# A change to a kernel

A Trainium2 kernel in Tile for eight cores. Each change is traced through the code before it is run; then its result is given, and at the end why.

## The inputs

From the reference program:

~~~python
D_MODEL = 1024
BATCH = 1
SEQ = 256
DEPTH = 1
MEM_LEN = 256
MEM_HEADS = 4
MEM_HEAD_DIM = D_MODEL // MEM_HEADS
A_HEADS = 8
A_HEAD_DIM = 64
A_WIDTH = A_HEADS * A_HEAD_DIM
MOBA_BLOCK = 256
MOBA_TOPK = 3
B_HEADS = 4
B_QK_DIM = 64
B_V_DIM = 2 * B_QK_DIM
B_QK_WIDTH = B_HEADS * 2 * B_QK_DIM
B_WIDTH = B_HEADS * B_V_DIM
MIX_WIDTH = A_WIDTH + B_WIDTH
IN_WIDTH = 3 * A_WIDTH + 2 * B_QK_WIDTH + B_WIDTH
IN_SPLITS = [A_WIDTH, 2 * A_WIDTH, 3 * A_WIDTH, 3 * A_WIDTH + B_QK_WIDTH, 3 * A_WIDTH + 2 * B_QK_WIDTH]
N_ATT_HEADS = A_HEADS + B_HEADS
REL_BUCKETS = 32
REL_MAX_DIST = 128
D_FF = -(-8 * D_MODEL // (3 * 256)) * 256
Q_BLOCK = 128
EPS = 1e-6
NEG_INF = -1e30
kernel_name = "hybrid_moba_diffattn_parallel_heads"
_drawn_inputs = setup_float32
def setup_float32(seed: int = 0) -> dict:
    key = jax.random.key(0)
    ks = jax.random.split(key, 24)
    f32 = jnp.float32
    def w(k, shape, fan_in):
        return jax.random.normal(k, shape, f32) * (fan_in ** -0.5)
    def gain(k, shape):
        return 1.0 + 0.02 * jax.random.normal(k, shape, f32)
    return {
        "x": jax.random.normal(ks[0], (BATCH, SEQ, D_MODEL), f32),
        "mem": jax.random.normal(ks[1], (BATCH, MEM_LEN, D_MODEL), f32),
        "mix_norm_g": gain(ks[2], (DEPTH, D_MODEL)),
        "w_in": w(ks[3], (DEPTH, D_MODEL, IN_WIDTH), D_MODEL),
        "moba_out_g": gain(ks[4], (DEPTH, A_WIDTH)),
        "diff_lambda": 0.1 * jax.random.normal(ks[5], (DEPTH, 4, B_QK_DIM), f32),
        "diff_subln_g": gain(ks[6], (DEPTH, B_V_DIM)),
        "w_out": w(ks[7], (DEPTH, MIX_WIDTH, D_MODEL), MIX_WIDTH),
        "rel_bias_table": 0.5 * jax.random.normal(ks[8], (REL_BUCKETS, N_ATT_HEADS), f32),
        "cross_norm_g": gain(ks[9], (DEPTH, D_MODEL)),
        "mem_norm_g": gain(ks[10], (DEPTH, D_MODEL)),
        "w_cq": w(ks[11], (DEPTH, D_MODEL, MEM_HEADS * MEM_HEAD_DIM), D_MODEL),
        "w_ck": w(ks[12], (DEPTH, D_MODEL, MEM_HEADS * MEM_HEAD_DIM), D_MODEL),
        "w_cv": w(ks[13], (DEPTH, D_MODEL, MEM_HEADS * MEM_HEAD_DIM), D_MODEL),
        "w_co": w(ks[14], (DEPTH, MEM_HEADS * MEM_HEAD_DIM, D_MODEL), MEM_HEADS * MEM_HEAD_DIM),
        "ffn_norm_g": gain(ks[15], (DEPTH, D_MODEL)),
        "w_gate": w(ks[16], (DEPTH, D_MODEL, D_FF), D_MODEL),
        "w_up": w(ks[17], (DEPTH, D_MODEL, D_FF), D_MODEL),
        "w_down": w(ks[18], (DEPTH, D_FF, D_MODEL), D_FF),
        "final_norm_g": gain(ks[19], (D_MODEL,)),
    }
def setup_float32(seed=0):
    import zlib
    import numpy as np
    out = dict(_drawn_inputs(seed))
    spreads = {}
    factors = {'moba_out_g': 5.146,
     'diff_subln_g': 5.799,
     'cross_norm_g': 8.0,
     'mem_norm_g': 8.0,
     'ffn_norm_g': 4.955,
     'final_norm_g': 2.853}
    for name, (base, spread) in spreads.items():
        noise = np.random.default_rng([zlib.crc32(name.encode()), seed]).standard_normal(out[name].shape)
        drawn = base * np.exp(spread * noise) if base else spread * noise
        out[name] = __import__('jax').numpy.asarray(drawn.astype(out[name].dtype))
    for name, factor in factors.items():
        out[name] = (out[name] * factor).astype(out[name].dtype)
    return out
def setup_inputs():
    return {k: jnp.asarray(v).astype(jnp.bfloat16) for k, v in setup_float32(0).items()}
~~~

## The kernel

This version passes the check below.

~~~python
import math
import ml_dtypes
import numpy as np
import concourse.bass as bass
from concourse import mybir
BF = mybir.dt.bfloat16
HF = mybir.dt.float16
F32 = mybir.dt.float32
Alu = mybir.AluOpType
Act = mybir.ActivationFunctionType
AX = mybir.AxisListType
ENG = mybir.EngineType
GROUPS = [list(range(8))]
ALL = ("core_a", "core_b", "hbm")
EPS = 1e-6
NEG = -1e30
LAMBDA_INIT = 0.8 - 0.6 * math.exp(0.0)
BUCKET_STARTS = list(range(17)) + [19, 21, 24, 27, 31, 35, 40, 46, 52, 59, 67, 77, 87, 99, 113]
FF = [(0, 128), (128, 128), (256, 96)]
def input_shard_spec():
    return {
        "w_in": (None, None, "hbm"),
        "moba_out_g": (None, ("core_a", "core_b")),
        "w_out": (None, None, ALL),
        "w_cq": (None, None, ("core_a", "core_b")),
        "w_ck": (None, None, ("core_a", "core_b")),
        "w_cv": (None, None, ("core_a", "core_b")),
        "w_co": (None, None, ALL),
        "cross_norm_g": (None, ALL),
        "ffn_norm_g": (None, ALL),
        "w_gate": (None, None, ALL),
        "w_up": (None, None, ALL),
        "w_down": (None, ALL, None),
    }
def _bucket_onehot():
    oh = np.zeros((33, 512), np.float32)
    for j in range(512):
        d = 255 - j
        if d < 0:
            oh[32, j] = 1.0
        else:
            oh[max(b for b, s in enumerate(BUCKET_STARTS) if d >= s), j] = 1.0
    return oh.astype(ml_dtypes.bfloat16)
def _identities():
    eye = np.eye(128, dtype=np.float32)
    return np.concatenate([eye, eye[::-1]], axis=1).astype(ml_dtypes.bfloat16)
def _row_group_ones():
    key = np.arange(128) // 4
    return (key[:, None] == key[None, :]).astype(np.float32)
def kernel(tc, ins, outs):
    nc = tc.nc
    c_ident = nc.inline_tensor(_identities(), name="c_ident")
    c_onehot = nc.inline_tensor(_bucket_onehot(), name="c_onehot")
    c_rows = nc.inline_tensor(_row_group_ones(), name="c_rows")
    w_in = ins["w_in"][0].rearrange("(k p) n -> p k n", p=128)
    def kpn(name):
        return ins[name][0].rearrange("(k p) n -> p k n", p=128)
    with (
        tc.sbuf_pool(name="sb", bufs=1) as sb,
        tc.psum_pool(name="ps", bufs=1) as ps,
    ):
        def tl(shape, dt, name):
            return sb.tile(shape, dt, name=name)
        def psf(name):
            return ps.tile([128, 512], F32, name=name, tag="mm", bufs=5)
        def psb(name, dt=HF):
            return ps.tile([128, 1024], dt, name=name, tag="tr", bufs=2)
        all1 = [tl([128, 8, 130], HF, f"all1{t}") for t in range(2)]
        all2 = tl([128, 8, 128], HF, "all2")
        sa2 = tl([128, 8, 2], F32, "sa2")
        all3 = [tl([128, 8, 128], HF, f"all3{j}") for j in range(2)]
        all4 = [tl([128, 8, 130], HF, f"all4{t}") for t in range(2)]
        red = tl([128, 8, 256], BF, "red")
        fin = tl([128, 8, 256], BF, "fin")
        shared = [*all1, all2, sa2, *all3, *all4, red, fin]
        with (
            tc.collective(replica_groups=GROUPS, sems=12, shared_outs=[a[:] for a in shared]) as cc,
            tc.manual_schedule(engines={ENG.PE, ENG.DVE, ENG.Activation, ENG.SP, ENG.Pool}),
            nc.allow_low_precision("row statistics travel as fp16 shares"),
        ):
            body(tc, nc, cc, sb, ps, tl, psf, psb, ins, outs, c_ident, c_onehot, c_rows, w_in, kpn,
                 all1, all2, sa2, all3, all4, red, fin)
def body(tc, nc, cc, sb, ps, tl, psf, psb, ins, outs, c_ident, c_onehot, c_rows, w_in, kpn,
         all1, all2, sa2, all3, all4, red, fin):
    sem_no = iter(range(12))
    def gather(dst, src, rearrange=None, sizes=None):
        sem = cc.sems[next(sem_no)]
        if rearrange is None:
            inc = cc.remote_dma_broadcast_einops(dst, src, remote_sem=sem, repeat="R p f -> S p R f")
        else:
            inc = cc.remote_dma_broadcast_einops(dst, src, remote_sem=sem, rearrange=rearrange, **({"sizes": sizes} if sizes else {}))
        cc.wait_inc(sem, inc, acquire=[dst])
    def after(inst, *others):
        for o in others:
            tc.add_manual_dep(inst.ins, o.ins.name,
                              mybir.DependencyInfo(mybir.DependencyClass.Sync, mybir.DependencyReason.DATA),
                              reason="keep this load behind the exchange")
    warm = tl([128, 512], BF, "warm")
    nc.vector.memset(warm[:], 0.0)
    tabt = tl([33, 12], BF, "tabt")
    nc.vector.memset(tabt[32:33, :], NEG)
    mh = tl([128, 2], F32, "mh")
    nc.vector.memset(mh[:], -0.5)
    epst = tl([128, 1], F32, "epst")
    nc.vector.memset(epst[:], EPS)
    scr = tl([128, 4], F32, "scr")
    def preload(func, i):
        nc.scalar.activation(scr[:, i:i + 1], epst[:], func)
    wup = ps.tile([128, 512], F32, name="wup", tag="wup", bufs=1)
    def warmup(n, cols=512):
        for i in range(n):
            nc.tensor.matmul(wup[:, 0:cols], warm[:, 0:128], warm[:, 0:cols], start=True, stop=True)
    xt = [tl([128, 1024], BF, f"xt{t}") for t in range(2)]
    idj = tl([128, 256], BF, "idj")
    ident, flip = idj[:, 0:128], idj[:, 128:256]
    onehot = tl([33, 512], BF, "onehot")
    grA = tl([8, 128], BF, "grA")
    nc.sync.dma_start(out=xt[0][:], in_=ins["x"][0, 0:128, :])
    nc.scalar.dma_start(out=idj[:], in_=c_ident[:, :])
    nc.scalar.dma_start(out=tabt[0:32, :], in_=ins["rel_bias_table"][:, :])
    nc.scalar.dma_start(out=xt[1][:], in_=ins["x"][0, 128:256, :])
    nc.scalar.dma_start(out=onehot[:], in_=c_onehot[:, :])
    preload(Act.Exp, 0)
    nc.gpsimd.dma_start(out=grA[:], in_=ins["mix_norm_g"][0].rearrange("(k p) -> k p", p=128))
    grB = tl([12, 128], BF, "grB")
    lamb = tl([128, 256], BF, "lamb")
    nc.gpsimd.dma_start(out=grB[4:12, :], in_=ins["mem_norm_g"][0].rearrange("(k p) -> k p", p=128))
    nc.gpsimd.dma_start(out=lamb[:], in_=ins["diff_lambda"].rearrange("o a b -> o (a b)").broadcast_to([128, 256]))
    nc.gpsimd.dma_start(out=grB[0:1, :], in_=ins["cross_norm_g"][:, :])
    nc.gpsimd.dma_start(out=grB[1:2, :], in_=ins["moba_out_g"][:, :])
    nc.gpsimd.dma_start(out=grB[2:3, :], in_=ins["diff_subln_g"][:, :])
    nc.gpsimd.dma_start(out=grB[3:4, :], in_=ins["ffn_norm_g"][:, :])
    pid_s = nc.sync.partition_id()
    pair_s = pid_s // 2
    wq, wk, wv = (tl([128, 8, 128], BF, n) for n in ("wq", "wk", "wv"))
    nc.sync.dma_start(out=wq[:], in_=w_in[:, :, bass.ds(pair_s * 128, 128)])
    nc.sync.dma_start(out=wk[:], in_=w_in[:, :, bass.ds(pair_s * 128 + 512, 128)])
    pid_v = nc.vector.partition_id()
    half_v = pid_v % 2
    pid_p = nc.tensor.partition_id()
    ones_h = tl([128, 128], HF, "ones_h")
    nc.vector.memset(ones_h[:], 1.0)
    zer = tl([128, 8], F32, "zer")
    nc.vector.memset(zer[:], 0.0)
    pay4 = [tl([128, 130], HF, f"pay4{t}") for t in range(2)]
    pay1 = [tl([128, 130], HF, f"pay1{t}") for t in range(2)]
    for t in range(2):
        nc.vector.memset(pay4[t][:, 129:130], 0.0)
        nc.vector.memset(pay1[t][:, 129:130], 0.0)
    kinds = tl([128, 2], F32, "kinds")
    nc.vector.memset(kinds[:, 0:1], 0.0)
    nc.vector.memset(kinds[:, 1:2], 1.0)
    kind = tl([128, 1], F32, "kind")
    nc.vector.tensor_copy(kind[:], kinds[:, bass.ds(half_v, 1)])
    mhk = tl([128, 1], F32, "mhk")
    nc.vector.tensor_scalar(mhk[:], kind[:], -0.5, None, op0=Alu.mult)
    nkind = tl([128, 1], F32, "nkind")
    nc.vector.tensor_scalar(nkind[:], kind[:], -1.0, 1.0, op0=Alu.mult, op1=Alu.add)
    def mean_of_shares(out, sa, name, eps=EPS):
        n = sa.shape[1]
        j8 = tl([128, n], F32, name)
        nc.vector.scalar_tensor_tensor(j8[:], sa, eps / n, zer[:, 0:n], op0=Alu.add, op1=Alu.add, accum_out=out)
    def two_norms(out, ss, name):
        v = tl([128, 2], F32, name)
        nc.vector.tensor_scalar(v[:, 0:1], ss[:, 0:1], EPS, None, op0=Alu.add)
        nc.vector.scalar_tensor_tensor(v[:, 1:2], ss[:, 1:2], EPS, ss[:, 2:3], op0=Alu.add, op1=Alu.add)
        nc.gpsimd.tensor_tensor(out, v[:], mh[:], op=Alu.pow)
    warmup(3)
    junk = tl([128, 1024], BF, "junk")
    junkv = tl([128, 512], F32, "junkv")
    ss1 = tl([128, 3], F32, "ss1")
    r1 = tl([128, 2], F32, "r1")
    nc.scalar.activation(junk[:], xt[0][:], Act.Square, scale=1.0 / 32, accum_out=ss1[:, 0:1])
    tabx = tl([33, 2, 4, 2], BF, "tabx")
    nc.vector.tensor_copy(tabx[:, :, :, 0], tabt[:, 0:8].rearrange("b (p m) -> b m p", m=2))
    nc.vector.tensor_copy(tabx[:, :, :, 1], tabt[:, 8:12].unsqueeze(1).broadcast_to([33, 2, 4]))
    tabs = tl([33, 2], BF, "tabs")
    nc.vector.tensor_copy(tabs[:].unsqueeze(2), tabx[:].rearrange("b m p k -> b m (p k)")[:, :, bass.ds(pid_v, 1)])
    def raw_transposes(src, tps, t):
        for k in range(8):
            nc.tensor.transpose(tps[k // 4][:, (k % 4) * 256 + t * 128:(k % 4) * 256 + (t + 1) * 128],
                                src[t][:, k * 128:(k + 1) * 128], ident)
    def evac_scaled(dst, tps, g, parts):
        for eng, kk, a, b in parts:
            v_ = tps[kk][:, a * 256:b * 256].rearrange("p (k q) -> p k q", q=256)
            if eng == "v":
                nc.vector.tensor_tensor(dst[:, kk * 4 + a:kk * 4 + b, :], v_,
                                        g[:, kk * 4 + a:kk * 4 + b].unsqueeze(2).broadcast_to([128, b - a, 256]), op=Alu.mult)
            else:
                for k in range(a, b):
                    nc.scalar.activation(dst[:, kk * 4 + k, :], tps[kk][:, k * 256:(k + 1) * 256], Act.Copy,
                                         scale=g[:, kk * 4 + k:kk * 4 + k + 1])
    xT = tl([128, 8, 256], HF, "xT")
    tps = [psb(f"xtp{kk}", BF) for kk in range(2)]
    raw_transposes(xt, tps, 0)
    bps = [psf(f"bps{i}") for i in range(2)]
    for i in range(2):
        nc.tensor.matmul(bps[i][0:2, 0:256], tabs[:], onehot[:, i * 256:(i + 1) * 256], start=True, stop=True)
    gpa = psf("gpa")
    nc.tensor.matmul(gpa[:, 0:8], grA[:], ident[0:8, 0:8], start=True, stop=True)
    raw_transposes(xt, tps, 1)
    brow = tl([2, 512], BF, "brow")
    nc.vector.tensor_copy(brow[:, 0:256], bps[0][0:2, 0:256])
    nc.scalar.copy(brow[:, 256:512], bps[1][0:2, 0:256])
    nc.vector.scalar_tensor_tensor(junkv[:], xt[1][:, 0:512], 1.0 / 1024, xt[1][:, 0:512], op0=Alu.mult, op1=Alu.mult, accum_out=ss1[:, 1:2])
    nc.scalar.activation(junk[:, 0:512], xt[1][:, 512:1024], Act.Square, scale=1.0 / 32, accum_out=ss1[:, 2:3])
    gA = tl([128, 8], F32, "gA")
    nc.vector.tensor_copy(gA[:], gpa[:, 0:8])
    lprod = tl([128, 2, 64], F32, "lprod")
    lv = lamb[:].rearrange("p (a b d) -> p a b d", a=2, b=2)
    nc.gpsimd.tensor_tensor(lprod[:], lv[:, :, 0, :], lv[:, :, 1, :], op=Alu.mult)
    two_norms(r1[:], ss1, "v_r1")
    evac_scaled(xT, tps, gA, [("v", 0, 0, 4), ("a", 1, 0, 4)])
    bias = [tl([128, 256], BF, f"bias{m}") for m in range(2)]
    for m in range(2):
        b0 = brow[m:m + 1, 0:384]
        nc.sync.dma_start(out=bias[m][:], in_=bass.AP(b0.tensor, b0.offset, [list(b0.ap[0]), [1, 128], [1, 256]]))
    nc.sync.dma_start(out=wv[:], in_=w_in[:, :, bass.ds(pair_s * 128 + 1024, 128)])
    wo = tl([128, 8, 128], BF, "wo")
    nc.sync.dma_start(out=wo[:], in_=kpn("w_out"))
    memt = [tl([128, 1024], BF, f"memt{t}") for t in range(2)]
    for t in range(2):
        nc.sync.dma_start(out=memt[t][:], in_=ins["mem"][0, t * 128:(t + 1) * 128, :])
    wck = tl([128, 8, 256], BF, "wck")
    nc.sync.dma_start(out=wck[:], in_=kpn("w_ck"))
    wcq = tl([128, 8, 256], BF, "wcq")
    nc.sync.dma_start(out=wcq[:, 0:4, :], in_=kpn("w_cq")[:, 0:4, :])
    r1dg = tl([128, 2, 128], HF, "r1dg")
    for t in range(2):
        nc.vector.tensor_scalar(r1dg[:, t, :], ident, r1[:, t:t + 1], None, op0=Alu.mult)
    lsum = tl([128, 2], F32, "lsum")
    nc.vector.reduce_sum(lsum[:], lprod[:], axis=AX.X)
    ident_h = tl([128, 128], HF, "ident_h")
    nc.vector.tensor_copy(ident_h[:], ident)
    warmup(3)
    p_q = psf("p_q")
    for k in range(8):
        nc.tensor.matmul(p_q[:, 0:256], wq[:, k, :], xT[:, k, :], start=(k == 0), stop=(k == 7))
    r1p = psf("r1p")
    nc.tensor.matmul(r1p[:, 0:256], ones_h[:], r1dg[:].rearrange("p t q -> p (t q)"), start=True, stop=True)
    r1b = tl([128, 256], F32, "r1b")
    nc.scalar.copy(r1b[:], r1p[:, 0:256])
    mixer = tl([128, 2, 2, 128], HF, "mixer")
    nc.gpsimd.tensor_copy(mixer[:, 0, 0, :], ident)
    nc.scalar.activation(mixer[:, 0, 1, :], ident, Act.Copy, scale=kind[:])
    lexp = tl([128, 2], F32, "lexp")
    nc.scalar.activation(lexp[:], lsum[:], Act.Exp)
    p_k = psf("p_k")
    for k in range(8):
        nc.tensor.matmul(p_k[:, 0:256], wk[:, k, :], xT[:, k, :], start=(k == 0), stop=(k == 7))
    gpb = psf("gpb")
    nc.tensor.matmul(gpb[:, 0:12], grB[:], ident[0:12, 0:12], start=True, stop=True)
    qT = tl([128, 256], HF, "qT")
    nc.vector.scalar_tensor_tensor(qT[:], p_q[:, 0:256], 0.125, r1b[:], op0=Alu.mult, op1=Alu.mult)
    kT = tl([128, 256], HF, "kT")
    nc.vector.tensor_tensor(kT[:], p_k[:, 0:256], r1b[:], op=Alu.mult)
    gB = tl([128, 12], F32, "gB")
    nc.vector.tensor_copy(gB[:], gpb[:, 0:12])
    g_cross, g_ffn, g_mem = gB[:, 0:1], gB[:, 3:4], gB[:, 4:12]
    nlam = tl([128, 1], F32, "nlam")
    nc.vector.scalar_tensor_tensor(nlam[:], lexp[:, 1:2], LAMBDA_INIT, lexp[:, 0:1], op0=Alu.subtract, op1=Alu.subtract)
    mix = tl([128, 2], F32, "mix")
    nc.vector.tensor_scalar(mix[:, 0:1], nlam[:], kind[:], None, op0=Alu.mult)
    nc.vector.tensor_scalar(mix[:, 1:2], nlam[:], kind[:], nkind[:], op0=Alu.mult, op1=Alu.add)
    for i in range(2):
        nc.scalar.activation(mixer[:, 1, i, :], ident, Act.Copy, scale=mix[:, i:i + 1])
    g_head = tl([128, 1], F32, "g_head")
    g_sub = tl([128, 1], F32, "g_sub")
    nc.gpsimd.tensor_scalar(g_sub[:], gB[:, 2:3], 1.0 - LAMBDA_INIT, kind[:], op0=Alu.mult, op1=Alu.mult)
    nc.gpsimd.tensor_scalar(g_head[:], gB[:, 1:2], nkind[:], g_sub[:], op0=Alu.mult, op1=Alu.add)
    units = [(m, t) for t in range(2) for m in range(2)]
    nmx = tl([128, 4], F32, "nmx")
    sm = tl([128, 4], F32, "sm")
    rs = tl([128, 4], F32, "rs")
    pr = tl([128, 4, 256], HF, "pr")
    dgs = tl([128, 4, 256], HF, "dgs")
    S = [psf(f"S{m}{t}") for m, t in units]
    for t in range(2):
        n = (t + 1) * 128
        for m in range(2):
            nc.tensor.matmul(S[2 * t + m][:, 0:n], qT[m * 64:(m + 1) * 64, t * 128:(t + 1) * 128], kT[m * 64:(m + 1) * 64, 0:n],
                             start=True, stop=False)
        for m in range(2):
            nc.tensor.matmul(S[2 * t + m][:, 0:n], flip, bias[m][:, 256 - n:256], start=False, stop=True)
    v = tl([128, 2, 128], HF, "v")
    p_v = psf("p_v")
    for t in range(2):
        for k in range(8):
            nc.tensor.matmul(p_v[:, t * 128:(t + 1) * 128], xT[:, k, t * 128:(t + 1) * 128], wv[:, k, :], start=(k == 0), stop=(k == 7))
    def softmax_rows(i, n):
        nc.vector.tensor_reduce(nmx[:, i:i + 1], S[i][:, 0:n], axis=AX.X, op=Alu.max, negate=True)
        nc.scalar.activation(pr[:, i, 0:n], S[i][:, 0:n], Act.Exp, bias=nmx[:, i:i + 1], accum_out=sm[:, i:i + 1])
    def mixers(t):
        nc.vector.reciprocal(rs[:, 2 * t:2 * t + 2], sm[:, 2 * t:2 * t + 2])
        for m in range(2):
            nc.vector.tensor_scalar(dgs[:, 2 * t + m, :], mixer[:, m, :, :].rearrange("p a b -> p (a b)"), rs[:, 2 * t + m:2 * t + m + 1], None, op0=Alu.mult)
    T = []
    def transposed(t):
        tT = psf(f"tT{t}")
        for kb in range(t + 1):
            for m in range(2):
                nc.tensor.matmul(tT[:, kb * 256:(kb + 1) * 256], pr[:, 2 * t + m, kb * 128:(kb + 1) * 128], dgs[:, 2 * t + m, :],
                                 start=(m == 0), stop=(m == 1))
        T.append(tl([128, t + 1, 2, 128], HF, f"T{t}"))
        return tT
    od = []
    def outputs(t):
        o_ = psf(f"od{t}")
        for i in range(2):
            for kb in range(t + 1):
                nc.tensor.matmul(o_[:, i * 64:(i + 1) * 64], T[t][:, kb, i, :], v[:, kb, i * 64:(i + 1) * 64], start=(kb == 0), stop=(kb == t))
        od.append(o_)
    ssd = tl([128, 2], F32, "ssd")
    vd = tl([128, 2], F32, "vd")
    rd = tl([128, 2], F32, "rd")
    odb = tl([128, 2, 128], HF, "odb")
    dgd = tl([128, 2, 128], HF, "dgd")
    def norms(t):
        c = slice(t, t + 1)
        nc.scalar.activation(junk[:, t * 128:(t + 1) * 128], od[t][:, 0:128], Act.Square, accum_out=ssd[:, c])
        nc.gpsimd.tensor_scalar(vd[:, c], ssd[:, c], 1.0 / 128, EPS, op0=Alu.mult, op1=Alu.add)
        nc.gpsimd.tensor_tensor(rd[:, c], vd[:, c], mhk[:], op=Alu.pow)
        nc.gpsimd.tensor_scalar(pay1[t][:, 128:129], ssd[:, c], 1.0 / 512, None, op0=Alu.mult)
    def send_heads(t):
        oT = psf(f"odT{t}")
        nc.tensor.matmul(oT[:, 0:128], odb[:, t, :], dgd[:, t, :], start=True, stop=True)
        e = nc.vector.tensor_scalar(pay1[t][:, 0:128], oT[:, 0:128], g_head[:], None, op0=Alu.mult)
        gather(all1[t][:], pay1[t][:])
        return e
    ssm = tl([128, 2, 2], F32, "ssm")
    def mem_squares(eng, t, i):
        half = memt[t][:, i * 512:(i + 1) * 512]
        if eng == "a":
            nc.scalar.activation(junk[:, i * 512:(i + 1) * 512], half, Act.Square, scale=1.0 / 32, accum_out=ssm[:, t, i:i + 1])
        else:
            nc.vector.scalar_tensor_tensor(junkv[:], half, 1.0 / 1024, half, op0=Alu.mult, op1=Alu.mult, accum_out=ssm[:, t, i:i + 1])
    softmax_rows(0, 128)
    softmax_rows(1, 128)
    softmax_rows(2, 256)
    softmax_rows(3, 256)
    mixers(0)
    nc.scalar.activation(v[:, 0, :], p_v[:, 0:128], Act.Copy, scale=r1[:, 0:1])
    tT0 = transposed(0)
    mixers(1)
    nc.scalar.copy(T[0][:].rearrange("p a b c -> p (a b c)"), tT0[:, 0:256])
    nc.scalar.activation(v[:, 1, :], p_v[:, 128:256], Act.Copy, scale=r1[:, 1:2])
    outputs(0)
    tT1 = transposed(1)
    norms(0)
    nc.vector.tensor_copy(odb[:, 0, :], od[0][:, 0:128])
    nc.vector.tensor_copy(T[1][:, 0, :, :].rearrange("p b c -> p (b c)"), tT1[:, 0:256])
    nc.scalar.copy(T[1][:, 1, :, :].rearrange("p b c -> p (b c)"), tT1[:, 256:512])
    nc.vector.tensor_scalar(dgd[:, 0, :], ident, rd[:, 0:1], None, op0=Alu.mult)
    warmup(1)
    outputs(1)
    norms(1)
    nc.vector.tensor_copy(odb[:, 1, :], od[1][:, 0:128])
    e1a = send_heads(0)
    mtps = [psb(f"mtp{kk}", BF) for kk in range(2)]
    raw_transposes(memt, mtps, 0)
    mem_squares("a", 0, 0)
    mem_squares("a", 0, 1)
    nc.vector.tensor_scalar(dgd[:, 1, :], ident, rd[:, 1:2], None, op0=Alu.mult)
    e1 = send_heads(1)
    after(nc.sync.dma_start(out=wcq[:, 4:8, :], in_=kpn("w_cq")[:, 4:8, :]), e1)
    wcv = tl([128, 8, 256], BF, "wcv")
    nc.sync.dma_start(out=wcv[:], in_=kpn("w_cv"))
    raw_transposes(memt, mtps, 1)
    mT = tl([128, 8, 256], HF, "mT")
    evac_scaled(mT, mtps, g_mem, [("v", 0, 0, 4), ("a", 1, 0, 4)])
    mem_squares("v", 1, 0)
    mem_squares("a", 1, 1)
    vm_ = tl([128, 2], F32, "vm_")
    rm = tl([128, 2], F32, "rm")
    nc.vector.scalar_tensor_tensor(vm_[:], ssm[:, :, 0], EPS, ssm[:, :, 1], op0=Alu.add, op1=Alu.add)
    warmup(2)
    pb = [psf(f"pb{t}") for t in range(2)]
    for t in range(2):
        nc.tensor.matmul(pb[t][:, 0:128], ident, xt[t][:, bass.ds(pid_p * 128, 128)], start=True, stop=False)
    pa = [psf(f"pa{t}") for t in range(2)]
    x1 = tl([128, 2, 128], HF, "x1")
    x1p = [psb(f"x1p{t}") for t in range(2)]
    pay2 = tl([128, 4, 2, 128], HF, "pay2")
    pas = tl([128, 256], F32, "pas")
    va = tl([128, 2], F32, "va")
    ra = tl([128, 2], F32, "ra")
    for t in range(2):
        for h in range(4):
            nc.tensor.matmul(pa[t][:, 0:128], all1[t][:, 2 * h, 0:128], wo[:, h, :], start=(h == 0), stop=(h == 3))
        for h in range(4):
            nc.tensor.matmul(pb[t][:, 0:128], all1[t][:, 2 * h + 1, 0:128], wo[:, 4 + h, :], start=False, stop=(h == 3))
        mean_of_shares(va[:, t:t + 1], all1[t][:, 0:8:2, 128], f"j8a{t}")
        nc.gpsimd.tensor_tensor(ra[:, t:t + 1], va[:, t:t + 1], mh[:, 0:1], op=Alu.pow)
        nc.scalar.copy(pas[:, t * 128:(t + 1) * 128], pa[t][:, 0:128])
    nc.gpsimd.tensor_tensor(rm[:], vm_[:], mh[:], op=Alu.pow)
    p_kc = psf("p_kc")
    def keys(j, ks=range(8)):
        for k in ks:
            nc.tensor.matmul(p_kc[:, j * 256:(j + 1) * 256], wck[:, k, j * 128:(j + 1) * 128], mT[:, k, :], start=(k == 0), stop=(k == 7))
    keys(0, range(2))
    for t in range(2):
        nc.vector.scalar_tensor_tensor(x1[:, t, :], pas[:, t * 128:(t + 1) * 128], ra[:, t:t + 1], pb[t][:, 0:128], op0=Alu.mult, op1=Alu.add)
        nc.tensor.transpose(x1p[t][:, 0:128], x1[:, t, :], ident_h[:])
    e2b = nc.scalar.activation(pay2[:, :, 0, :], x1p[0][:, 0:128].unsqueeze(1).broadcast_to([128, 4, 128]), Act.Copy, scale=g_cross)
    e2 = nc.vector.tensor_scalar(pay2[:, :, 1, :], x1p[1][:, 0:128].unsqueeze(1).broadcast_to([128, 4, 128]), g_cross, None, op0=Alu.mult)
    gather(all2[:], pay2[:].rearrange("p a b q -> p (a b) q"), rearrange="R p S f -> S p R f")
    sq2 = tl([128, 2], F32, "sq2")
    nc.scalar.activation(junk[:, 0:128], x1[:, 0, :], Act.Square, scale=0.5, accum_out=sq2[:, 0:1])
    nc.vector.scalar_tensor_tensor(junkv[:, 0:128], x1[:, 1, :], 0.25, x1[:, 1, :], op0=Alu.mult, op1=Alu.mult, accum_out=sq2[:, 1:2])
    gather(sa2[:], sq2[:])
    wco = tl([128, 4, 2, 128], BF, "wco")
    after(nc.sync.dma_start(out=wco[:], in_=ins["w_co"][0].rearrange("(h p j) n -> p h j n", p=128, j=2)), e2, e2b)
    wg = tl([128, 8, 352], BF, "wg")
    wu = tl([128, 8, 352], BF, "wu")
    nc.sync.dma_start(out=wg[:, 0:4, :], in_=kpn("w_gate")[:, 0:4, :])
    nc.sync.dma_start(out=wg[:, 4:8, :], in_=kpn("w_gate")[:, 4:8, :])
    keys(0, range(2, 8))
    keys(1)
    rmdg = tl([128, 2, 128], HF, "rmdg")
    for t in range(2):
        nc.vector.tensor_scalar(rmdg[:, t, :], ident, rm[:, t:t + 1], None, op0=Alu.mult)
    rmp = psf("rmp")
    nc.tensor.matmul(rmp[:, 0:256], ones_h[:], rmdg[:].rearrange("p t q -> p (t q)"), start=True, stop=True)
    rmb = tl([128, 256], F32, "rmb")
    nc.scalar.copy(rmb[:], rmp[:, 0:256])
    kc = tl([128, 2, 256], HF, "kc")
    nc.vector.tensor_tensor(kc[:], p_kc[:].rearrange("p (j m) -> p j m", j=2), rmb[:].unsqueeze(1).broadcast_to([128, 2, 256]), op=Alu.mult)
    vc = tl([128, 2, 256], HF, "vc")
    p_vc = [psf(f"p_vc{t}") for t in range(2)]
    def mem_values(t):
        for k in range(8):
            nc.tensor.matmul(p_vc[t][:, 0:256], mT[:, k, t * 128:(t + 1) * 128], wcv[:, k, :], start=(k == 0), stop=(k == 7))
        nc.scalar.activation(vc[:, t, :], p_vc[t][:, 0:256], Act.Copy, scale=rm[:, t:t + 1])
    mem_values(0)
    warmup(2)
    qc = tl([128, 2, 128], HF, "qc")
    p_qc = [psf(f"p_qc{j}") for j in range(2)]
    for j in range(2):
        for k in range(8):
            nc.tensor.matmul(p_qc[j][:, 0:128], wcq[:, k, j * 128:(j + 1) * 128], all2[:, k, :], start=(k == 0), stop=(k == 7))
        if j == 0:
            nc.scalar.copy(qc[:, 0, :], p_qc[0][:, 0:128])
        else:
            nc.vector.tensor_copy(qc[:, 1, :], p_qc[1][:, 0:128])
    sc = psf("sc")
    for j in range(2):
        nc.tensor.matmul(sc[:, 0:256], qc[:, j, :], kc[:, j, :], start=(j == 0), stop=(j == 1))
    v2 = tl([128, 1], F32, "v2")
    mean_of_shares(v2[:], sa2[:, :, bass.ds(half_v, 1)].rearrange("p r o -> p (r o)"), "j82", eps=256 * EPS)
    r2s = tl([128, 1], F32, "r2s")
    nc.gpsimd.tensor_tensor(r2s[:], v2[:], mh[:, 0:1], op=Alu.pow)
    nmc = tl([128, 1], F32, "nmc")
    nc.vector.tensor_reduce(nmc[:], sc[:, 0:256], axis=AX.X, op=Alu.max, negate=True)
    nms = tl([128, 1], F32, "nms")
    nc.vector.tensor_tensor(nms[:], nmc[:], r2s[:], op=Alu.mult)
    pc = tl([128, 256], HF, "pc")
    smc = tl([128, 1], F32, "smc")
    nc.scalar.activation(pc[:], sc[:, 0:256], Act.Exp, bias=nms[:], scale=r2s[:], accum_out=smc[:])
    mem_values(1)
    rsc = tl([128, 1], F32, "rsc")
    nc.vector.reciprocal(rsc[:], smc[:])
    dgc = tl([128, 128], HF, "dgc")
    nc.vector.tensor_scalar(dgc[:], ident, rsc[:], None, op0=Alu.mult)
    tC = psf("tC")
    for kb in range(2):
        nc.tensor.matmul(tC[:, kb * 128:(kb + 1) * 128], pc[:, kb * 128:(kb + 1) * 128], dgc[:], start=True, stop=True)
    pcT = tl([128, 2, 128], HF, "pcT")
    nc.vector.tensor_copy(pcT[:].rearrange("p a b -> p (a b)"), tC[:, 0:256])
    pay3 = [tl([128, 128], HF, f"pay3{j}") for j in range(2)]
    vcj = vc[:].rearrange("p t (d j) -> p t j d", j=2)
    ocs = [psf(f"oc{j}") for j in range(2)]
    for j in range(2):
        for kb in range(2):
            nc.tensor.matmul(ocs[j][:, 0:128], vcj[:, kb, j, :], pcT[:, kb, :], start=(kb == 0), stop=(kb == 1))
        if j == 0:
            nc.vector.tensor_copy(pay3[j][:], ocs[j][:, 0:128])
        else:
            e3 = nc.scalar.copy(pay3[j][:], ocs[j][:, 0:128])
        gather(all3[j][:], pay3[j][:])
    after(nc.sync.dma_start(out=wu[:, 0:4, :], in_=kpn("w_up")[:, 0:4, :]), e3)
    preload(Act.Silu, 1)
    px2 = [psf(f"px2{t}") for t in range(2)]
    for t in range(2):
        nc.tensor.matmul(px2[t][:, 0:128], ident_h[:], x1[:, t, :], start=True, stop=False)
    warmup(7)
    for j in range(2):
        for t in range(2):
            for h in range(4):
                nc.tensor.matmul(px2[t][:, 0:128], all3[j][:, 2 * h + t, :], wco[:, h, j, :],
                                 start=False, stop=(j == 1 and h == 3))
    x2 = tl([128, 2, 128], HF, "x2")
    x2p = [psb(f"x2p{t}") for t in range(2)]
    for t in range(2):
        nc.vector.tensor_copy(x2[:, t, :], px2[t][:, 0:128])
        nc.tensor.transpose(x2p[t][:, 0:128], x2[:, t, :], ident_h[:])
        nc.scalar.activation(junk[:, t * 128:(t + 1) * 128], px2[t][:, 0:128], Act.Square, scale=1.0 / 32,
                             accum_out=pay4[t][:, 128:129])
    for t in range(2):
        e4 = nc.vector.tensor_scalar(pay4[t][:, 0:128], x2p[t][:, 0:128], g_ffn, None, op0=Alu.mult)
        gather(all4[t][:], pay4[t][:])
    after(nc.sync.dma_start(out=wu[:, 4:8, :], in_=kpn("w_up")[:, 4:8, :]), e4)
    wdn = tl([128, 3, 1024], BF, "wdn")
    nc.sync.dma_start(out=wdn[:, 0:2, :], in_=ins["w_down"][0, 0:256, :].rearrange("(k p) n -> p k n", p=128))
    nc.sync.dma_start(out=wdn[0:96, 2, :], in_=ins["w_down"][0, 256:352, :])
    rowg = tl([128, 128], F32, "rowg")
    nc.sync.dma_start(out=rowg[:], in_=c_rows[:, :])
    g4 = tl([128, 256], BF, "g4")
    nc.sync.dma_start(out=g4[:], in_=ins["final_norm_g"].rearrange("(q f) -> q f", q=4).unsqueeze(0).broadcast_to([32, 4, 256]))
    warmup(5)
    hid = tl([128, 2, 352], BF, "hid")
    part = tl([128, 2, 1024], BF, "part")
    r3 = [tl([128, 1], F32, f"r3{t}") for t in range(2)]
    pgu = [[None, None], [None, None]]
    def gate_up(t, i):
        w = (wg, wu)[i]
        p = pgu[t][i] = psf(f"p{'gu'[i]}{t}")
        for k in range(8):
            nc.tensor.matmul(p[:, 0:352], all4[t][:, k, 0:128], w[:, k, :], start=(k == 0), stop=(k == 7))
    def norm3(t):
        v3 = tl([128, 1], F32, f"v3{t}")
        mean_of_shares(v3[:], all4[t][:, :, 128], f"j83{t}")
        nc.gpsimd.tensor_tensor(r3[t][:], v3[:], mh[:, 0:1], op=Alu.pow)
    def act(t):
        pg, pu = pgu[t]
        sg = tl([128, 352], F32, f"sg{t}")
        nc.scalar.activation(sg[:], pg[:, 0:352], Act.Silu, scale=r3[t][:])
        nc.vector.scalar_tensor_tensor(hid[:, t, :], pu[:, 0:352], r3[t][:], sg[:], op0=Alu.mult, op1=Alu.mult)
    hTs = []
    def flip_hidden(t):
        hp = psb(f"hp{t}", BF)
        for i, (f0, fn) in enumerate(FF):
            nc.tensor.transpose(hp[0:fn, i * 128:(i + 1) * 128], hid[:, t, f0:f0 + fn], ident)
        hT = tl([128, 3, 128], BF, f"hT{t}")
        nc.vector.tensor_copy(hT[:, 0:2, :].rearrange("p a b -> p (a b)"), hp[:, 0:256])
        nc.vector.tensor_copy(hT[0:96, 2, :], hp[0:96, 256:384])
        hTs.append(hT)
    pds = [[None, None], [None, None]]
    def down(t, n):
        pds[t][n] = psf(f"pd{t}{n}")
        for i, (f0, fn) in enumerate(FF):
            nc.tensor.matmul(pds[t][n][:], hTs[t][0:fn, i, :], wdn[0:fn, i, n * 512:(n + 1) * 512], start=(i == 0), stop=(i == 2))
    def send_partial(t):
        pd = pds[t]
        nc.vector.tensor_copy(part[:, t, 0:512], pd[0][:])
        nc.scalar.copy(part[:, t, 512:1024], pd[1][:])
        own = part[:, t, bass.ds(pid_v * 128, 128)]
        nc.vector.tensor_tensor(own, own, x2[:, t, :], op=Alu.add)
        gather(red[t * 64:(t + 1) * 64, :, :], part[:, t, :], rearrange="R (S a) (q f) -> S (a q) R f", sizes={"q": 4, "a": 16})
    norm3(0)
    gate_up(0, 0)
    gate_up(0, 1)
    act(0)
    norm3(1)
    gate_up(1, 0)
    flip_hidden(0)
    gate_up(1, 1)
    act(1)
    preload(Act.Abs_reciprocal_sqrt, 2)
    down(0, 0)
    flip_hidden(1)
    down(0, 1)
    send_partial(0)
    down(1, 0)
    down(1, 1)
    send_partial(1)
    o = outs[0][0].rearrange("(t s a) (q f) -> t (a q) s f", t=2, s=8, a=16, q=4)
    ss4 = tl([128, 1], F32, "ss4")
    r4 = tl([128, 1], F32, "r4")
    y = tl([128, 256], BF, "y")
    sl = [slice(0, 64), slice(64, 128)]
    x3s = []
    def fold(t):
        s = sl[t]
        x3 = psf(f"x3{t}")
        for r in range(8):
            nc.tensor.matmul(x3[s, 0:256], ident[s, s], red[s, r, :], start=(r == 0), stop=(r == 7))
        x3s.append(x3)
    def finish(t):
        s = sl[t]
        x3 = x3s[t]
        nc.scalar.activation(junk[s, 0:256], x3[s, 0:256], Act.Square, scale=1.0 / 32, accum_out=ss4[s, :])
        ssr = psf(f"ssr{t}")
        nc.tensor.matmul(ssr[s, 0:1], rowg[s, s], ss4[s, :], start=True, stop=True)
        nc.scalar.activation(r4[s, :], ssr[s, 0:1], Act.Abs_reciprocal_sqrt, bias=epst[s, :])
        nc.vector.scalar_tensor_tensor(y[s, :], x3[s, 0:256], r4[s, :], g4[s, :], op0=Alu.mult, op1=Alu.mult)
        gather(fin[s, :, :], y[s, :])
    fold(0)
    warmup(2)
    finish(0)
    fold(1)
    finish(1)
    for t in range(2):
        nc.sync.dma_start(out=o[t], in_=fin[t * 64:(t + 1) * 64, :, :])
~~~

## The check

Each version is built for the chip and then run in the instruction-level simulator with its race detector on. The run must end, and the outputs must be finite and agree with the reference within bounds. A version can fail by a data race, a semaphore race, a deadlock, NaN or inf, wrong values, a read of memory that it has not written, or a refusal by the build. The simulator fills memory that was never written with NaN and refuses most reads of bytes that still belong to an earlier tile. Tile gives a tile its slot at its first write; tiles of one tag take their slots in the order in which the code first writes them, while other ready work may be reordered; a deadlock over slots is found when the kernel is built. The race detector takes semaphore waits and drains, with what follows from them, as order. Queue order serves between TensorE's matmuls and transposes, except in the row-tile case below; on another engine it does not order a compute instruction's write after an earlier compute instruction's read, whatever the distance. It also counts as data races, when nothing orders them, two engines on one PSUM bank and 32-partition quadrant, reads included; two matmuls from different row tiles of one tiling mode into one bank and quadrant; and two Pool instructions in which different Q7 cores both read or both write the same 16 partitions, the cores being counted from each operand's start partition. A wait on an engine's compute instruction covers its earlier compute instructions. Most reads of SBUF or PSUM bytes last written under another tensor's name are refused, padding included.

## Change 1, to the kernel above

~~~diff
--- before.py
+++ after.py
@@ -117,8 +117,8 @@
     grA = tl([8, 128], BF, "grA")
     nc.sync.dma_start(out=xt[0][:], in_=ins["x"][0, 0:128, :])
     nc.scalar.dma_start(out=idj[:], in_=c_ident[:, :])
+    nc.sync.dma_start(out=xt[1][:], in_=ins["x"][0, 128:256, :])
     nc.scalar.dma_start(out=tabt[0:32, :], in_=ins["rel_bias_table"][:, :])
-    nc.scalar.dma_start(out=xt[1][:], in_=ins["x"][0, 128:256, :])
     nc.scalar.dma_start(out=onehot[:], in_=c_onehot[:, :])
     preload(Act.Exp, 0)
     nc.gpsimd.dma_start(out=grA[:], in_=ins["mix_norm_g"][0].rearrange("(k p) -> k p", p=128))
@@ -252,11 +252,6 @@
     nc.tensor.matmul(gpb[:, 0:12], grB[:], ident[0:12, 0:12], start=True, stop=True)
     qT = tl([128, 256], HF, "qT")
     nc.vector.scalar_tensor_tensor(qT[:], p_q[:, 0:256], 0.125, r1b[:], op0=Alu.mult, op1=Alu.mult)
-    kT = tl([128, 256], HF, "kT")
-    nc.vector.tensor_tensor(kT[:], p_k[:, 0:256], r1b[:], op=Alu.mult)
-    gB = tl([128, 12], F32, "gB")
-    nc.vector.tensor_copy(gB[:], gpb[:, 0:12])
-    g_cross, g_ffn, g_mem = gB[:, 0:1], gB[:, 3:4], gB[:, 4:12]
     nlam = tl([128, 1], F32, "nlam")
     nc.vector.scalar_tensor_tensor(nlam[:], lexp[:, 1:2], LAMBDA_INIT, lexp[:, 0:1], op0=Alu.subtract, op1=Alu.subtract)
     mix = tl([128, 2], F32, "mix")
@@ -264,6 +259,11 @@
     nc.vector.tensor_scalar(mix[:, 1:2], nlam[:], kind[:], nkind[:], op0=Alu.mult, op1=Alu.add)
     for i in range(2):
         nc.scalar.activation(mixer[:, 1, i, :], ident, Act.Copy, scale=mix[:, i:i + 1])
+    kT = tl([128, 256], HF, "kT")
+    nc.vector.tensor_tensor(kT[:], p_k[:, 0:256], r1b[:], op=Alu.mult)
+    gB = tl([128, 12], F32, "gB")
+    nc.vector.tensor_copy(gB[:], gpb[:, 0:12])
+    g_cross, g_ffn, g_mem = gB[:, 0:1], gB[:, 3:4], gB[:, 4:12]
     g_head = tl([128, 1], F32, "g_head")
     g_sub = tl([128, 1], F32, "g_sub")
     nc.gpsimd.tensor_scalar(g_sub[:], gB[:, 2:3], 1.0 - LAMBDA_INIT, kind[:], op0=Alu.mult, op1=Alu.mult)
@@ -311,19 +311,17 @@
                 nc.tensor.matmul(o_[:, i * 64:(i + 1) * 64], T[t][:, kb, i, :], v[:, kb, i * 64:(i + 1) * 64], start=(kb == 0), stop=(kb == t))
         od.append(o_)
     ssd = tl([128, 2], F32, "ssd")
-    vd = tl([128, 2], F32, "vd")
     rd = tl([128, 2], F32, "rd")
-    odb = tl([128, 2, 128], HF, "odb")
-    dgd = tl([128, 2, 128], HF, "dgd")
+    odn = tl([128, 2, 128], HF, "odn")
     def norms(t):
         c = slice(t, t + 1)
-        nc.scalar.activation(junk[:, t * 128:(t + 1) * 128], od[t][:, 0:128], Act.Square, accum_out=ssd[:, c])
-        nc.gpsimd.tensor_scalar(vd[:, c], ssd[:, c], 1.0 / 128, EPS, op0=Alu.mult, op1=Alu.add)
-        nc.gpsimd.tensor_tensor(rd[:, c], vd[:, c], mhk[:], op=Alu.pow)
-        nc.gpsimd.tensor_scalar(pay1[t][:, 128:129], ssd[:, c], 1.0 / 512, None, op0=Alu.mult)
+        nc.scalar.activation(junk[:, t * 128:(t + 1) * 128], od[t][:, 0:128], Act.Square, scale=128 ** -0.5, accum_out=ssd[:, c])
+        nc.gpsimd.tensor_scalar(rd[:, c], ssd[:, c], EPS, mhk[:], op0=Alu.add, op1=Alu.pow)
+        nc.gpsimd.tensor_scalar(pay1[t][:, 128:129], ssd[:, c], 0.25, None, op0=Alu.mult)
     def send_heads(t):
-        oT = psf(f"odT{t}")
-        nc.tensor.matmul(oT[:, 0:128], odb[:, t, :], dgd[:, t, :], start=True, stop=True)
+        nc.vector.tensor_scalar(odn[:, t, :], od[t][:, 0:128], rd[:, t:t + 1], None, op0=Alu.mult)
+        oT = psb(f"odT{t}")
+        nc.tensor.transpose(oT[:, 0:128], odn[:, t, :], ident_h[:])
         e = nc.vector.tensor_scalar(pay1[t][:, 0:128], oT[:, 0:128], g_head[:], None, op0=Alu.mult)
         gather(all1[t][:], pay1[t][:])
         return e
@@ -347,32 +345,26 @@
     outputs(0)
     tT1 = transposed(1)
     norms(0)
-    nc.vector.tensor_copy(odb[:, 0, :], od[0][:, 0:128])
     nc.vector.tensor_copy(T[1][:, 0, :, :].rearrange("p b c -> p (b c)"), tT1[:, 0:256])
     nc.scalar.copy(T[1][:, 1, :, :].rearrange("p b c -> p (b c)"), tT1[:, 256:512])
-    nc.vector.tensor_scalar(dgd[:, 0, :], ident, rd[:, 0:1], None, op0=Alu.mult)
     warmup(1)
     outputs(1)
     norms(1)
-    nc.vector.tensor_copy(odb[:, 1, :], od[1][:, 0:128])
     e1a = send_heads(0)
-    mtps = [psb(f"mtp{kk}", BF) for kk in range(2)]
-    raw_transposes(memt, mtps, 0)
-    mem_squares("a", 0, 0)
-    mem_squares("a", 0, 1)
-    nc.vector.tensor_scalar(dgd[:, 1, :], ident, rd[:, 1:2], None, op0=Alu.mult)
+    for t, i in ((0, 0), (0, 1), (1, 0)):
+        mem_squares("a", t, i)
+    warmup(2, 256)
     e1 = send_heads(1)
     after(nc.sync.dma_start(out=wcq[:, 4:8, :], in_=kpn("w_cq")[:, 4:8, :]), e1)
     wcv = tl([128, 8, 256], BF, "wcv")
     nc.sync.dma_start(out=wcv[:], in_=kpn("w_cv"))
-    raw_transposes(memt, mtps, 1)
+    mtps = [psb(f"mtp{kk}", BF) for kk in range(2)]
+    for t in range(2):
+        raw_transposes(memt, mtps, t)
     mT = tl([128, 8, 256], HF, "mT")
     evac_scaled(mT, mtps, g_mem, [("v", 0, 0, 4), ("a", 1, 0, 4)])
-    mem_squares("v", 1, 0)
-    mem_squares("a", 1, 1)
     vm_ = tl([128, 2], F32, "vm_")
     rm = tl([128, 2], F32, "rm")
-    nc.vector.scalar_tensor_tensor(vm_[:], ssm[:, :, 0], EPS, ssm[:, :, 1], op0=Alu.add, op1=Alu.add)
     warmup(2)
     pb = [psf(f"pb{t}") for t in range(2)]
     for t in range(2):
@@ -392,7 +384,8 @@
         mean_of_shares(va[:, t:t + 1], all1[t][:, 0:8:2, 128], f"j8a{t}")
         nc.gpsimd.tensor_tensor(ra[:, t:t + 1], va[:, t:t + 1], mh[:, 0:1], op=Alu.pow)
         nc.scalar.copy(pas[:, t * 128:(t + 1) * 128], pa[t][:, 0:128])
-    nc.gpsimd.tensor_tensor(rm[:], vm_[:], mh[:], op=Alu.pow)
+        if t == 0:
+            mem_squares("v", 1, 1)
     p_kc = psf("p_kc")
     def keys(j, ks=range(8)):
         for k in ks:
@@ -401,6 +394,8 @@
     for t in range(2):
         nc.vector.scalar_tensor_tensor(x1[:, t, :], pas[:, t * 128:(t + 1) * 128], ra[:, t:t + 1], pb[t][:, 0:128], op0=Alu.mult, op1=Alu.add)
         nc.tensor.transpose(x1p[t][:, 0:128], x1[:, t, :], ident_h[:])
+    nc.vector.scalar_tensor_tensor(vm_[:], ssm[:, :, 0], EPS, ssm[:, :, 1], op0=Alu.add, op1=Alu.add)
+    nc.gpsimd.tensor_tensor(rm[:], vm_[:], mh[:], op=Alu.pow)
     e2b = nc.scalar.activation(pay2[:, :, 0, :], x1p[0][:, 0:128].unsqueeze(1).broadcast_to([128, 4, 128]), Act.Copy, scale=g_cross)
     e2 = nc.vector.tensor_scalar(pay2[:, :, 1, :], x1p[1][:, 0:128].unsqueeze(1).broadcast_to([128, 4, 128]), g_cross, None, op0=Alu.mult)
     gather(all2[:], pay2[:].rearrange("p a b q -> p (a b) q"), rearrange="R p S f -> S p R f")
~~~

### Trace

**1. The hunks.**
- a: the load of `xt[1]` moves from the scalar queue to sync, after `xt[0]`.
- b: `kT`, `gB` and `g_cross/g_ffn/g_mem` move below `nlam`, `mix` and the two `mixer[:, 1, i, :]` activations. PSUM `p_k` and `gpb` are read later.
- c: `vd`, `odb` and `dgd` go and `odn` comes. `norms` uses a scaled Square and one Pool add/pow. `send_heads` scales `od` on Vector and transposes into `psb` (tag `tr`, bufs 2) instead of a matmul into `psf` (tag `mm`, bufs 5).
- d: the `odb`/`dgd` writes go. Three ACT memory squares and `warmup(2, 256)` stand between the sends. `mtps` is created after both sends.
- e: `mem_squares("v", 1, 1)` goes into the t == 0 trip of the `pa` loop.
- f: `vm_` and `rm` move after the `x1` loop.

**2. Load of xt[1].** The bytes and the tile are the same, and the readers `raw_transposes(xt, tps, 1)`, the two square halves and `pb` all follow it. No other DMA writes `xt[1]`. Nothing reads it on the strength of queue position, since Tile makes the readers of this load wait for it.

**3. The reordered Vector block.** Can the new order close a cycle? Vector goes `qT`, `nlam`, `mix` 0, `mix` 1, `kT`, `gB`. `nlam` needs `lexp`. ACT's queue before it is `r1b` (needs `r1p`), `mixer[:, 0, 1]` (needs `kind`) and `lexp` (needs `lsum`, an earlier Vector instruction). None needs `kT` or `gB`. PE's `p_k` and `gpb` are issued without waiting for `kT`.
Slots of `mm`: bps0, bps1, gpa, p_q, r1p fill the five; p_k and gpb reuse those of bps0 and bps1, which were freed by the `brow` copies. S00 takes gpa's, S10 r1p's, S01 p_q's, S11 p_k's (freed by `kT`), p_v gpb's (freed by `gB`). S00's matmul needs `kT` anyway. `gB` and `kT` wait on no S tile, so no cycle arises. `g_sub` and `g_head` are still written after `gB`, and the first uses of `g_mem` and `g_cross` come later still.

**4. Arithmetic of norms.** Old: ssd = sum(od²), vd = ssd/128 + EPS, share = ssd/512. New: scale 128^-0.5 gives ssd = sum/128; rd = (ssd + EPS)^mhk; share = 0.25·sum/128 = sum/512. All agree. `mhk` is -0.5 or -0.0, and the base is positive, so a kind-0 core gets 1.

**5. Legality of the Pool instruction.** `nc.gpsimd.tensor_scalar(rd[:, c], ssd[:, c], EPS, mhk[:], op0=Alu.add, op1=Alu.pow)` has all operands in SBUF and F32, with an immediate and a [128,1] pointer. `g_sub` already mixes those two kinds on Pool. Pow already runs on Pool as `tensor_tensor`; whether pow is accepted as a second op with a pointer scalar is a point on which the Trainium skill does not say. It remains a small doubt. The operand shapes and memories break no stated rule. Pool's operands all start at partition 0, so the cores line up.

**6. The transpose.** Old: out[d,q] = Σ odb[p,d]·diag(rd)[p,q] = od[q,d]·rd[q]. New: `odn[q,d] = od[q,d]*rd[q]`, then its transpose: the same matrix, with one more fp16 rounding. Is the destination right for a transpose? The PSUM page of the Trainium skill says that transposes write the input dtype uncast; `odn` is HF and `psb` defaults to HF, 1024 × 2 B = one bank. The output is 128 contiguous elements from offset 0, so every pair is an aligned word. `ident_h` is HF and was written before `p_q`. Magnitudes after the norm stay near √128 at most, within fp16. The whole [128,128] of `odn[:, t, :]` is written before it is read.

**7. Bank sharing on od[t].** ACT's Square and Vector's `odn` scale both read the bank. Are they apart in time? `odn` needs `rd`, which needs `ssd`, which Square writes through its accumulator. The semaphore chain ACT → Pool → Vector orders them. Vector's T[1] copy and ACT's T[1] copy both read tT1, as before; Tile serializes same-bank pairs of two engines within a tensor.

**8. Slots of tag tr.** First-write order: xtp0, xtp1, odT0, odT1, mtp0, mtp1, x1p0, x1p1, x2p0, x2p1, hp0, hp1. odT0 waits for Vector's evac of xtp0 and odT1 for ACT's four copies of xtp1, both long before. mtp0 waits for the `pay1[0]` write, mtp1 for the `pay1[1]` write; both Vector instructions stand before `evac_scaled(mT, ...)` and need only `g_head` and the transposes. x1p0 and x1p1 wait for the two mT evacuations, queued ahead of `pas` and `x1`. No first write waits on something behind it.

**9. Slots of tag mm without odT.** After p_v: tT0 (S00's), od0 (S10's), tT1 (S01's), od1 (S11's); pb0, pb1, pa0, pa1 and p_kc take the slots of p_v, tT0, od0, tT1 and od1, in the order in which these come free. `od[0]` now lives until `send_heads(0)`, after `outputs(1)`. Does od1 need od0's slot? No: it takes S11's, released by its Exp. The tiles that take od0's and od1's slots need the Vector `odn` reads for t = 0 and t = 1, both ahead. rmp takes pa0's, freed by the first `pas` copy, which `x1` t = 0 reads and PE reaches via `x1p[0]` before rmp. The rest keeps its sequence: p_vc0, p_qc0, p_qc1, sc, p_vc1, tC and on. The shift brings no row-tile clash: each fold and S row tile writes its own tile.

**10. The memory squares.** `ssm` cells: (0,0), (0,1), (1,0) from ACT; (1,1) from Vector in the `pa` loop at t == 0. All four are written once, before `vm_` reads `ssm[:, :, 0]` and `ssm[:, :, 1]`. The scaling agrees: (1/32)² = 1/1024. `junk` is written by ACT only and never read; `junkv` by Vector only. `memt` is complete by its DMA's semaphore.

**11. vm_ and rm.** Could Vector and Pool wait on each other? Pool: pay1 work, gathers, ra 0, ra 1, rm. Vector: va 0, square, va 1, x1 0, x1 1, `vm_`. x1 waits for ra, which precedes rm on Pool; rm waits for `vm_`. That is acyclic. The first readers of `rm` are `rmdg` and `mem_values(0)`, both later in the code. The all2 gather stands after rm and needs `e2`, `e2b`, neither of which reads rm.

**12. Exchange and leftovers.** `next(sem_no)` is still drawn in the order all1[0], all1[1], all2, sa2, and so on, on every core. `pay1[t]` column 128 is from Pool, 129 from memset, 0:128 from Vector: all 130 are written. `after(..., e1)` still names the Vector write that `send_heads(1)` returns. `warmup(2, 256)` fits `warmup(n, cols=512)` and touches only `wup`. No removed name (`vd`, `odb`, `dgd`) survives. SBUF shrinks.

**13. Weighing.** No fault was met. The riskiest new access is the fp16 transpose into the two `tr` slots between xtp and mtp; `raw_transposes(memt, mtps, t)` standing after `send_heads(1)`, with `e = nc.vector.tensor_scalar(pay1[t]...)` ahead, closes it. The residue is the Pool add/pow with a pointer exponent. The version is expected to pass.

Verdict before the run: it passes the check (chance of passing: 90 in 100).

### Result

The version was refused by the build.

~~~text
AssertionError: tensor_scalar on nc.gpsimd: op0=add and op1=pow must each be one of bypass, add, subtract, mult, max, min, is_equal, is_gt, is_ge, is_le, is_lt, the Pool engine's TENSOR_SCALAR op set (neuron-cc: NCC_IXCG966 "Instruction engine check failed (Pool)"; a bit-vector op pair is a Vector-engine-only form there, NCC_IBIR766). not_equal and the bit-vector ops run on nc.vector.tensor_scalar; divide, pow, mod and abs_max on neither engine's tensor_scalar
~~~

## Trying a fix

Step 5 rated the Pool add/pow a small doubt and went on; the build refuses it. The message says that Pool's `tensor_scalar` takes each of op0 and op1 only from a list of eleven ops, with add in it and pow not. The line is `nc.gpsimd.tensor_scalar(rd[:, c], ssd[:, c], EPS, mhk[:], op0=Alu.add, op1=Alu.pow)`, which change 1 made from two instructions. `g_sub` and `g_head` mix scalar kinds too, but use only mult and add. A repair has to take pow out of `tensor_scalar` and still give (ssd + EPS)^mhk. Vector's `tensor_scalar` is no way out, since the message bars pow there too. Pool's `tensor_tensor` with pow already serves `r1`, `ra`, `rm`, `r2s` and `r3`, so the add goes to a restored `vd` and the power follows. No other `tensor_scalar` in the kernel names pow.

~~~diff
--- before.py
+++ after.py
@@ -312,4 +312,5 @@
         od.append(o_)
     ssd = tl([128, 2], F32, "ssd")
+    vd = tl([128, 2], F32, "vd")
     rd = tl([128, 2], F32, "rd")
     odn = tl([128, 2, 128], HF, "odn")
@@ -317,5 +318,6 @@
         c = slice(t, t + 1)
         nc.scalar.activation(junk[:, t * 128:(t + 1) * 128], od[t][:, 0:128], Act.Square, scale=128 ** -0.5, accum_out=ssd[:, c])
-        nc.gpsimd.tensor_scalar(rd[:, c], ssd[:, c], EPS, mhk[:], op0=Alu.add, op1=Alu.pow)
+        nc.gpsimd.tensor_scalar(vd[:, c], ssd[:, c], EPS, None, op0=Alu.add)
+        nc.gpsimd.tensor_tensor(rd[:, c], vd[:, c], mhk[:], op=Alu.pow)
         nc.gpsimd.tensor_scalar(pay1[t][:, 128:129], ssd[:, c], 0.25, None, op0=Alu.mult)
     def send_heads(t):
~~~

Both instructions are now forms that the passing kernel already ran on Pool. The scaled Square stays, so `vd` is sum/128 + EPS and `rd` its power, as before. All operands start at partition 0, and `vd` holds 8 bytes of data per partition, which the first version also held. No PSUM slot changes. What is left is a fault that the refusal hid, in the fp16 transposes, the moved squares or the slots; the recount of both tags shows none. Chance of passing: 92 in 100.

The patched version passed the check.

The run confirms that the build accepts the split and that the rest of change 1 passes the check; the patched version was not run on a chip. The patch cures the fault for the check and gives up only the one-instruction add and power. `rd` could hold the sum instead of `vd`. Two statements are wrong: `g_head` takes "nkind[:], g_sub[:]", two pointers, so only `g_sub` mixes kinds; and the passing kernel had no add-only `tensor_scalar` on Pool.

## Why change 1 failed

Each ALU op of a Pool `tensor_scalar` has to belong to the op set of that instruction form, whatever its operands are. The rule comes from the build's message. The kernel before the change kept to it because its `tensor_scalar` into `vd` used only `mult` and `add`, while the power ran as a `tensor_tensor`, which that set does not bind.

On a chip. The build refuses this version, so no program exists and nothing reaches a chip.

The trace in hindsight. Step 5 went wrong. It quoted the very instruction, called the acceptance of pow "a small doubt", and then turned to operand shapes, memories and start partitions, none of which decides whether the op is accepted. Its two supports do not reach the question: `g_sub` shows Pool taking an immediate with a pointer scalar, but only with `mult`, and `tensor_tensor` with `pow` is another instruction. The printed code gave a warning short of proof: in the kernel before the change every `Alu.pow` (in `two_norms`, `rd`, `ra`, `rm`, `r2s`, `r3`) is a `tensor_tensor`, in `two_norms` and for `rd` and `rm` after a separate instruction that adds EPS.

Step 6 is wrong on one point, without effect on the result: it counts "one more fp16 rounding". The old form rounded both `od` (into `odb`) and `rd` (into `dgd`) to fp16 before the matmul, while the new one rounds only the product into `odn`, and the transpose copies it, so there is one rounding fewer. Step 9's order of first writes from `rmp` to `tC` holds when counted. The patched version, which leaves both tags' order alone, passed. Step 13 named the transpose as the riskiest access and ranked the deciding instruction as residue.

To carry over. When a change writes a `tensor_scalar` or gives one a new op, by fusing two instructions or otherwise, check each ALU op against what that instruction form accepts on that engine; `pow` in a `tensor_tensor` is no evidence for `pow` in a `tensor_scalar`.
